# A change to a kernel

A Trainium2 kernel in Tile. Each change is traced through the code before it is run; then its result is given, and at the end why.

## The inputs

From the reference program:

~~~python
D_MODEL = 2048
BATCH = 1
SEQ = 512
DEPTH = 1
RW_HEADS = 16
RW_HEAD = 64
RW_DIM = RW_HEADS * RW_HEAD
DECAY_LORA = 96
ICLR_LORA = 96
GATE_LORA = 256
GN_EPS = 64e-5
ATT_HEADS = 16
ATT_KV_HEADS = 4
ATT_GROUP = ATT_HEADS // ATT_KV_HEADS
ATT_HEAD = 64
ATT_Q_DIM = ATT_HEADS * ATT_HEAD
ATT_KV_DIM = ATT_KV_HEADS * ATT_HEAD
WINDOW = 128
BLOCK = 128
D_FF = 5632
CONV_W = 3
RMS_EPS = 1e-6
NEG_BIG = -1e30
RW_SHIFT_COLS = 3 * RW_DIM + DECAY_LORA + ICLR_LORA + GATE_LORA
ATT_COLS = ATT_Q_DIM + 2 * ATT_KV_DIM
GATE_COLS = 2 * D_MODEL
IN_COLS = RW_SHIFT_COLS + ATT_COLS + GATE_COLS
kernel_name = "hybrid_rwkv7_swa_gated_convffn"
_drawn_inputs = setup_inputs
def setup_inputs(seed: int = 0) -> dict:
    key = jax.random.key(seed)
    ks = jax.random.split(key, 26)
    f32 = jnp.float32
    L = DEPTH
    nrm = lambda k, shape, s: jax.random.normal(k, shape, f32) * s
    return {
        "x": nrm(ks[0], (BATCH, SEQ, D_MODEL), 1.0),
        "norm1_g": 1.0 + nrm(ks[1], (L, D_MODEL), 0.02),
        "w_in": nrm(ks[2], (L, D_MODEL, IN_COLS), D_MODEL ** -0.5),
        "rw_mu": jax.random.uniform(ks[3], (L, RW_SHIFT_COLS), f32),
        "rw_w0": jax.random.uniform(ks[4], (L, RW_DIM), f32, -6.0, -1.0),
        "rw_w2": nrm(ks[5], (L, DECAY_LORA, RW_DIM), 0.1 * DECAY_LORA ** -0.5),
        "rw_a0": nrm(ks[6], (L, RW_DIM), 0.5),
        "rw_a2": nrm(ks[7], (L, ICLR_LORA, RW_DIM), ICLR_LORA ** -0.5),
        "rw_g2": nrm(ks[8], (L, GATE_LORA, RW_DIM), GATE_LORA ** -0.5),
        "rw_k_k": 0.85 + nrm(ks[9], (L, RW_DIM), 0.02),
        "rw_k_a": 1.0 + nrm(ks[10], (L, RW_DIM), 0.02),
        "rw_r_k": nrm(ks[11], (L, RW_HEADS, RW_HEAD), 0.1),
        "rw_gn_w": 1.0 + nrm(ks[12], (L, RW_DIM), 0.02),
        "rw_gn_b": nrm(ks[13], (L, RW_DIM), 0.02),
        "q_norm_g": 1.0 + nrm(ks[14], (L, ATT_HEAD), 0.02),
        "k_norm_g": 1.0 + nrm(ks[15], (L, ATT_HEAD), 0.02),
        "attn_sinks": nrm(ks[16], (L, ATT_HEADS), 0.5),
        "w_branch": nrm(ks[17], (L, RW_DIM + ATT_Q_DIM, D_MODEL), RW_DIM ** -0.5),
        "w_out": nrm(ks[18], (L, D_MODEL, D_MODEL), D_MODEL ** -0.5),
        "norm2_g": 1.0 + nrm(ks[19], (L, D_MODEL), 0.02),
        "w_up": nrm(ks[20], (L, D_MODEL, 2 * D_FF), D_MODEL ** -0.5),
        "conv_w": nrm(ks[21], (L, CONV_W, 2 * D_FF), CONV_W ** -0.5),
        "conv_b": nrm(ks[22], (L, 2 * D_FF), 0.02),
        "w_down": nrm(ks[23], (L, D_FF, D_MODEL), D_FF ** -0.5),
    }
def setup_inputs(seed=0):
    import zlib
    import numpy as np
    out = dict(_drawn_inputs(seed))
    spreads = {}
    factors = {'norm1_g': 4.031,
     'rw_w2': 64.0,
     'rw_k_k': 200.0,
     'rw_k_a': 8.0,
     'rw_gn_w': 200.0,
     'rw_gn_b': 200.0,
     'q_norm_g': 200.0,
     'k_norm_g': 200.0,
     'attn_sinks': 31.4,
     'norm2_g': 32.272,
     'conv_b': 32.296}
    for name, (base, spread) in spreads.items():
        noise = np.random.default_rng([zlib.crc32(name.encode()), seed]).standard_normal(out[name].shape)
        drawn = base * np.exp(spread * noise) if base else spread * noise
        out[name] = __import__('jax').numpy.asarray(drawn.astype(out[name].dtype))
    for name, factor in factors.items():
        out[name] = (out[name] * factor).astype(out[name].dtype)
    return out
~~~

## The kernel

This version passes the check below. Parts that the changes do not touch are left out, as marked.

~~~python
from contextlib import ExitStack
import concourse.bass as bass
import concourse.tile as tile
import numpy as np
from concourse import mybir
from concourse._compat import with_exitstack
F32 = mybir.dt.float32
F32R = mybir.dt.float32r
F16 = mybir.dt.float16
I32 = mybir.dt.int32
AF = mybir.ActivationFunctionType
ALU = mybir.AluOpType
AX = mybir.AxisListType
PSUM = bass.MemoryType.PSUM
DRAM = bass.MemoryType.DRAM
P = 128
S = 512
NT = S // P
HD = 64
C = 64
NCH = S // C
BLK = 128
WIN = 128
RMS_EPS = 1e-6
GN_EPS = 64e-5
SQE = float(np.exp(-0.5))
LEVELS = (1, 2, 4, 8, 16, 32)
SG = 4096.0
GATES_PER_PAIR = 3
# ... lines 30 to 47 left out
        for nm, n in (
            ("r", self.RW), ("k", self.RW), ("v", self.RW), ("wd", self.DL), ("ad", self.AL),
            ("gd", self.GL), ("q", self.QD), ("ka", self.KVD), ("va", self.KVD),
            ("zr", self.D), ("za", self.D),
        ):
            setattr(self, "c_" + nm, c)
            c += n
    def z_tiles(self):
        c = []
        for t in range(self.NKV):
            c += [self.c_ka + t * P, self.c_va + t * P]
        c += [self.c_q + t * P for t in range(self.NQ)]
        c += [self.c_wd, self.c_ad] + [self.c_gd + t * P for t in range(self.GL // P)]
        for p in range(self.NP):
            c += [getattr(self, "c_" + n) + p * P for n in "krv"]
        return c + [self.c_zr + t * P for t in range(2 * self.NK)]
CONST_PARTS = (
# ... lines 65 to 68 left out
CONST_AT = {}
# ... lines 70 to 73 left out
NCONST = _at
def shape_constants():
    out = np.zeros((P, NCONST), np.float32)
    def put(nm, a):
        o, n = CONST_AT[nm]
        out[:, o : o + n] = a
# ... lines 80 to 83 left out
    both = np.concatenate([s < t, s < t, s <= t, s <= t], axis=1)
    at_home = np.tile(np.repeat((i // C)[:, None] == np.arange(2)[None, :], C, axis=1), 2)
# ... lines 86 to 94 left out
    same = si // C == ti // C
# ... lines 96 to 102 left out
PROWS = {}
def param_rows(d):
    rows, at = {}, 0
    for nm, n in (
        ("mu", 3 * d.NP), ("a0", d.NP), ("k_k", d.NP), ("k_a", d.NP), ("r_k", d.NP), ("gn_w", d.NP),
        ("gn_b", d.NP), ("n1g", d.NK), ("n2g", d.NK), ("mugd", d.GL // P), ("muwd", 1), ("muad", 1),
        ("qg", 1), ("kg", 1),
    ):
        rows[nm] = at
        at += n
    assert at <= P
    return rows
@with_exitstack
def block_kernel(ctx: ExitStack, tc: tile.TileContext, d: Dims, a: dict, out: bass.AP):
    nc = tc.nc
    act, dve, pool, pe, sync = nc.scalar, nc.vector, nc.gpsimd, nc.tensor, nc.sync
    NK, NP, NQ, NKV, NF = d.NK, d.NP, d.NQ, d.NKV, d.NF
    const = ctx.enter_context(tc.tile_pool(name="const", bufs=1))
    dram = ctx.enter_context(tc.tile_pool(name="scratch", bufs=1, space=DRAM))
    o_rw_d = [dram.tile([P, S], F32, name=f"o_rw_d{p}") for p in range(NP)]
    o_at_d = dram.tile([d.QD, S], F32, name="o_at_d")
    gate_d = dram.tile([2 * d.D, S], F32, name="gate_d")
    x1_d = dram.tile([S, d.D], F32, name="x1_d")
    DH = d.D // 2
    NB = {"o": NK // 4, "dn": NF // 4}
    right_d = {w: [dram.tile([7, P, 2, S // 2], F32, name=f"h_{w}{j}") for j in range(n)] for w, n in NB.items()}
    sum_d = {w: {m: [dram.tile([2, P, DH], F32, name=f"{m}_{w}{j}") for j in range(n)] for m in ("s1", "s2", "s3", "s4")}
             for w, n in NB.items()}
    ident = const.tile([P, P], F32, name="ident")
    sync.dma_start(ident, a["cst"][:, :P])
    ncv = 2 * NF
    par = const.tile([P, P + 4 * ncv], F32, name="par")
    abc = ExitStack()
    cstp = abc.enter_context(tc.tile_pool(name="cstp", bufs=1))
    cst = cstp.tile([P, NCONST - P], F32, name="cst")
    omu = cstp.tile([P, P], F32, name="omu")
    xd = a["x"]
    GF = 4
    BIG = max(NK * S, 4 * GF * S)
    big1 = abc.enter_context(tc.tile_pool(name="big1", bufs=1))
    xin = ExitStack()
    p0 = xin.enter_context(tc.tile_pool(name="x0", bufs=1))
    xt = [p0.tile([P, d.D], F32, name=f"xi{t}") for t in range(NT)]
    for t in range(NT):
        sync.dma_start(xt[t], xd[t * P : (t + 1) * P])
    K = {nm: cst[:, o - P : o - P + n] for nm, (o, n) in CONST_AT.items() if o}
    PR = param_rows(d)
    pcol = par[:, :P]
    cw = par[:, P:].rearrange("p (j n) -> p j n", j=4)
    sinkb = cstp.tile([P, d.HQ], F32, name="sinkb")
    half = cstp.tile([P, 3, NP], F32, name="half")
    qgs = cstp.tile([P, 1], F32, name="qgs")
    def col(nm, i=0):
        return pcol[:, PR[nm] + i : PR[nm] + i + 1]
    def rsqrt_small(pl, ss, scale, eps, mx=None):
        n = ss.shape[-1]
        tl = [pl.tile([P, 8], F32, name=f"rq{i}", tag=f"rq{i}", bufs=2)[:, :n] for i in range(3)]
# ... lines 160 to 173 left out
    def free(ins):
        return ins
    def split(hi, lo, src, pin=free):
        pin(act.activation(hi, src, AF.Copy))
        pin(dve.tensor_tensor(lo, src, hi.bitcast(F32) if hi.dtype == F32R else hi, op=ALU.subtract))
    def quarter(w, src, c):
        return sum_d[w][src][c] if isinstance(src, str) else a["w_" + w][src[0], src[1], 2 * c : 2 * c + 2]
# ... lines 181 to 188 left out
    def sums_along():
        if not jobs:
            return lambda: None
        w, (n, first, second), c, q = jobs.pop(0)
        dst = sum_d[w][n][c][q]
        pin(sync.dma_start(dst, quarter(w, first, c)[q], max_dma_last_dim=4096))
        return lambda: pool.dma_start(dst, quarter(w, second, c)[q], accum_op=ALU.add, max_dma_last_dim=4096)
    wp = {"n": 0, "step": 3}
    def open_weights(stack, nraw, nhl, side):
        wp["raw"] = stack.enter_context(tc.tile_pool(name="wraw", bufs=nraw, side=side, reuse_waits="tile"))
        wp["hl"] = stack.enter_context(tc.tile_pool(name="whl", bufs=nhl, side=side, reuse_waits="tile"))
    def load_w(src, pl=None, bufs=None, pin=free):
        nk, ncol = src.shape[1:]
        n = nk * ncol
        raw = wp["raw"].tile([P, 512], F32, name="raw", tag="raw")[:, :n].rearrange("p (k c) -> p k c", c=ncol)
        wp["last"] = sync.dma_start(raw, src)
        hi, lo = ((pl or wp["hl"]).tile([P, 512], F32R, name=nm, tag=nm, bufs=bufs)[:, :n].rearrange("p (k c) -> p k c", c=ncol)
                  for nm in ("whi", "wlo"))
        pin(act.activation(hi, raw, AF.Copy))
        pin(dve.tensor_tensor(lo, raw, hi.bitcast(F32), op=ALU.subtract))
# ... lines 209 to 214 left out
    def project(acc, src, xhi, xlo):
        nk = src.shape[1]
        for k0 in range(0, nk, 4):
            n = min(4, nk - k0)
            whi, wlo = load_w(src[:, k0 : k0 + n])
            for j in range(n):
                k = k0 + j
                first, last = k == 0, k == nk - 1
                pe.matmul(acc, whi[:, j], xhi[:, k], start=first, stop=False)
                pe.matmul(acc, whi[:, j], xlo[:, k], start=False, stop=False)
                pe.matmul(acc, wlo[:, j], xhi[:, k], start=False, stop=last)
# ... lines 226 to 231 left out
    def big(pl, nm, tag, dt=F32R):
        return pl.tile([P, BIG], dt, name=nm, tag=tag)
    def by_k(t, n=NK):
        return t[:, : n * S].rearrange("p (k s) -> p k s", s=S)
    pa = ExitStack()
    open_weights(pa, 4, 4, "right")
    if True:
# ... lines 239 to 241 left out
        accp = pa.enter_context(tc.tile_pool(name="accA", bufs=3, space=PSUM, side="right", reuse_waits="tile"))
        heads = [accp.tile([P, S], F32, name="acc", tag="acc") for _ in range(2)]
        first = dict(zip((d.c_ka, d.c_va), heads))
        with tc.tile_pool(name="x0_ps", bufs=5, space=PSUM) as ps0:
            ssum = p0.tile([P, NT], F32, name="ssum")
            HT = NT // 2
            for t in range(NT):
                sq = p0.tile([P, d.D], F32, name="sqx", tag="sqx", bufs=1)
                act.activation(sq, xt[t], AF.Square, accum_out=ssum[:, t : t + 1])
            def scales(h):
                return rsqrt_small(p0, ssum[:, h * HT : (h + 1) * HT], 1.0 / d.D, RMS_EPS)
            def scaled(h, t, r, eng):
                x = xt[h * HT + t]
                if eng is dve:
                    pin(dve.tensor_scalar(x, x, r[:, t : t + 1], None, op0=ALU.mult))
                else:
                    pin(act.activation(x, x, AF.Copy, scale=r[:, t : t + 1]))
            def columns(h, k):
                hs = slice(h * HT * P, (h + 1) * HT * P)
                ps = ps0.tile([P, HT * P], F32, name="ps_x", tag="x")
                for t in range(HT):
                    pin(pe.transpose(ps[:, t * P : (t + 1) * P], xt[h * HT + t][:, k * P : (k + 1) * P], ident))
                g = col("n1g", k)
                pin(act.activation(xhi[:, k, hs], ps, AF.Identity, scale=g))
                pin(dve.scalar_tensor_tensor(xlo[:, k, hs], ps, g, xhi[:, k, hs].bitcast(F32), op0=ALU.mult, op1=ALU.subtract))
            def weights(i, k):
                ws[i].append(load_w(zt[(d.c_ka, d.c_va)[i]][:, k : k + 4], p0, 2 * NK // 4, pin))
            def half_mm(i, h, k):
                hs = slice(h * HT * P, (h + 1) * HT * P)
                whi, wlo = (w[:, k % 4] for w in ws[i][k // 4])
                for j, (l, r) in enumerate(((whi, xhi), (whi, xlo), (wlo, xhi))):
                    pin(pe.matmul(heads[i][:, hs], l, r[:, k, hs], start=h == 0 and k + j == 0,
                                  stop=k == NK - 1 and j == 2, skip_group_check=True))
# ... lines 275 to 299 left out
        def ztile(c0):
            if c0 in first:
                return first.pop(c0)
            acc = accp.tile([P, S], F32, name="acc", tag="acc")
            project(acc, zt[c0], xhi, xlo)
            return acc
        gp = pa.enter_context(tc.tile_pool(name="gate", bufs=1, side="right"))
        gates = list(range(2 * NK))
        def emit_gate():
            if not gates:
                return
            i = gates.pop(0)
            acc = ztile(d.c_zr + i * P)
            g = gp.tile([P, S], F32, name="gt", tag="gt")
            act.activation(g, acc, AF.Tanh, scale=0.5)
            act.dma_start(gate_d[i * P : (i + 1) * P], g)
        def head_stats(ps, sq):
            dst = ps[:, 0 : 2 * NT].rearrange("p (h t) -> p t h", h=2)
            for t in range(NT):
                pe.matmul(dst[:, t], sq[:, t * P : (t + 1) * P], K["sel2"], start=True, stop=True)
        def head_rows(pl, ps, rs, tag="lg", bufs=1):
            pe.transpose(ps[0 : 2 * NT, 0:P], rs, ident)
            sm = pl.tile([2 * NT, P], F32, name="rsT", tag="rsT", bufs=2)
            dve.tensor_copy(sm, ps[0 : 2 * NT, 0:P])
            rd = dram.tile([2 * NT, P], F32, name="rsd", tag="rsd", bufs=4)
            sync.dma_start(rd, sm)
            rb = pl.tile([P, S], F32, name="rsb", tag=tag, bufs=bufs)
            src = rd.rearrange("(h t) c -> h (t c)", h=2)
            for h in range(2):
                sync.dma_start(rb[h * HD : (h + 1) * HD], src[h : h + 1].to_broadcast([HD, S]))
            return rb
        with ExitStack() as pt:
            ap_ = pt.enter_context(tc.tile_pool(name="att", bufs=1, reuse_waits="tile"))
            sps = pt.enter_context(tc.tile_pool(name="sc_ps", bufs=1, space=PSUM, reuse_waits="tile"))
            mps = pt.enter_context(tc.tile_pool(name="mi_ps", bufs=3, space=PSUM, reuse_waits="tile"))
            def small():
                return mps.tile([P, S], F32, name="mi", tag="mi")
            unscaled = []
            def finish():
                if unscaled:
                    dst, z, rb, then = unscaled.pop()
                    pin(dve.tensor_tensor(dst, z, rb, op=ALU.mult))
                    then()
            def qk_norm(acc, gain, dst, then=lambda: None):
                z = ap_.tile([P, S], F32, name="zq", tag="zq", bufs=3)
                dve.tensor_scalar(z, acc, gain, None, op0=ALU.mult)
                sq = ap_.tile([P, S], F32, name="sqq", tag="sqq", bufs=2)
                act.activation(sq, acc, AF.Square)
                ps = small()
                head_stats(ps, sq)
                rs = rsqrt_small(ap_, ps[:, 0 : 2 * NT], 1.0 / HD, RMS_EPS)
                rb = head_rows(ap_, small(), rs, bufs=2)
                finish()
                unscaled.append((dst, z, rb, then))
            NHK = d.KVD // HD
            khl = [[ap_.tile([P, S], F32R, name=f"k{e}{h}") for e in ("hi", "lo")] for h in range(NHK)]
            vt = ap_.tile([P, NT, d.KVD], F32, name="vt")
            for t in range(NKV):
                acc = ztile(d.c_ka + t * P)
                kn = ap_.tile([P, S], F32, name="kn", tag="kn", bufs=2)
                def copies(t=t, kn=kn):
                    parts = [ap_.tile([P, S], F32R, name=f"kn{e}", tag=f"kn{e}") for e in ("hi", "lo")]
                    split(*parts, kn)
                    for h in range(2):
                        for i, part in enumerate(parts):
                            for e in range(2):
                                pool.dma_start(khl[2 * t + h][i][e * HD : (e + 1) * HD].bitcast(F32),
                                               part[h * HD : (h + 1) * HD].bitcast(F32))
                qk_norm(acc, col("kg"), kn, copies)
                acc = ztile(d.c_va + t * P)
                vf = ap_.tile([P, S], F32, name="vf", tag="zq", bufs=3)
# ... lines 371 to 375 left out
            GQ = d.HQ // NHK
            def queries(g):
                qn = []
                for j in range(GQ // 2):
                    acc = ztile(d.c_q + (g * GQ // 2 + j) * P)
                    q = ap_.tile([P, S], F32, name="qn", tag="qn", bufs=2)
                    st = [ap_.tile([P, S], F32R, name=f"q{e}{j}", tag=f"q{e}{j}", bufs=2) for e in range(2)]
                    def stacked(q=q, st=st):
                        for e in range(2):
                            own, other = (slice(x * HD, (x + 1) * HD) for x in (e, 1 - e))
                            act.activation(st[e][own], q[own], AF.Copy)
                            dve.tensor_tensor(st[e][other], q[own], st[e][own].bitcast(F32), op=ALU.subtract)
# ... lines 388 to 391 left out
            for g in range(NHK):
# ... lines 393 to 398 left out
                oT = ap_.tile([P, GQ // 2, S], F32, name="oT", tag="oT", bufs=2)
                for n in range(NT):
# ... lines 401 to 403 left out
                    scp = [sps.tile([P, GQ // 2, 2 * BLK], F32, name=f"scp{e}", tag=f"scp{e}") for e in range(2)]
# ... lines 405 to 409 left out
                    sc = ap_.tile([P, GQ, 2 * BLK], F32, name="sc", tag="sc", bufs=2)
                    pr_ = ap_.tile([P, GQ, 2 * BLK], F32, name="pr", tag="pr", bufs=2)
# ... lines 412 to 415 left out
                    st = ap_.tile([P, 4, GQ], F32, name="st", tag="st", bufs=2)
# ... lines 417 to 428 left out
                    pT = ap_.tile([P, 2, GQ, BLK], F32, name="pT", tag="pT", bufs=2)
# ... lines 430 to 443 left out
                    ot = ap_.tile([P, GQ, HD], F32, name="ot", tag="ot", bufs=2)
# ... lines 445 to 451 left out
        with ExitStack() as pr:
            lp = pr.enter_context(tc.tile_pool(name="lora", bufs=1, reuse_waits="tile"))
            zp_ = pr.enter_context(tc.tile_pool(name="zpad", bufs=1, reuse_waits="tile"))
            bd = pr.enter_context(tc.tile_pool(name="bd", bufs=1, reuse_waits="tile"))
            wk = pr.enter_context(tc.tile_pool(name="wk", bufs=1, reuse_waits="tile"))
            blk = pr.enter_context(tc.tile_pool(name="blk_ps", bufs=3, space=PSUM, reuse_waits="tile"))
            chn = pr.enter_context(tc.tile_pool(name="chn_ps", bufs=2, space=PSUM, reuse_waits="tile"))
            zpads = []
            for i in range(2):
                z = zp_.tile([P, S + 1], F32, name=f"zpad{i}")
                pool.memset(z[:, 0:1], 0.0)
                zpads.append(z)
            def shifted(acc, mucol, dst, i):
                z = zpads[i]
                act.activation(z[:, 1:], acc, AF.Identity, scale=pcol[:, mucol : mucol + 1])
                dve.scalar_tensor_tensor(dst, acc, omu[:, mucol : mucol + 1], z[:, 0:S], op0=ALU.mult, op1=ALU.add)
            def wtile(tag, bufs=1):
                return wk.tile([P, S], F32, name=tag, tag=tag, bufs=bufs)
            def bulk():
                return blk.tile([P, S], F32, name="bulk", tag="bulk")
            NG = d.GL // P
            thw = lp.tile([P, S], F32, name="thw")
            ads = lp.tile([P, 1 + NG, S], F32, name="ads")
# ... lines 475 to 491 left out
            def bdtile(nm):
                t = bd.tile([P, NCH, P], F32, name=nm)
                pool.memset(t[0:C, :, C:P], 0.0)
                pool.memset(t[C:P, :, 0:C], 0.0)
                return t
            BX = bdtile("BX")
            BKK = bd.tile([P, NCH, P], F32, name="BKK")
            BAR = bd.tile([P, NCH, 2, 2, C], F32, name="BAR")
            pool.memset(BAR[0:C, :, :, 1], 0.0)
            pool.memset(BAR[C:P, :, :, 0], 0.0)
            MO, MD = (bd.tile([P, NCH, P], F32, name=n) for n in ("MO", "MD"))
            KD = bdtile("KD")
            SS, UU, VV, KV = (bd.tile([P, NCH, C], F32, name=n) for n in ("SS", "UU", "VV", "KV"))
            Et = bd.tile([P, NCH, C + 1], F32, name="Et")
            pool.memset(Et[:, :, 0:1], 1.0)
            going = bd.tile([P, S // 2], F32, name="going")
            pool.memset(going, 1.0)
            pool.memset(going.rearrange("p (n c) -> p n c", c=C)[:, :, 0:1], 0.0)
            AI = bd.tile([P, 2, NCH, P], F16, name="AI")
            BT = bd.tile([P, 2, NCH, P], F16, name="BT")
            def r3(ap, c=C):
                return ap.rearrange("p (n c) -> p n c", c=c)
            HV = ((0, C), (C, P))
            def fill(dst, src3, eng=None):
                for i, (lo, hi) in enumerate(HV):
                    if i == 0:
                        act.activation(dst[lo:hi, :, lo:hi], src3[lo:hi], AF.Copy)
                    else:
                        dve.tensor_copy(dst[lo:hi, :, lo:hi], src3[lo:hi])
            def lora(ps, w, lo, hi):
                for i in range(lo, hi):
                    pe.matmul(ps, w[:, i], ads[:, i], start=i == lo, stop=i == hi - 1)
            def early(p):
                wl = lp.tile([P, 2 + NG, P], F32, name="wl", tag="wl", bufs=2)
# ... lines 526 to 573 left out
            def late(p, st):
# ... lines 575 to 577 left out
                for h, (lo, hi) in enumerate(HV):
                    ol, oh = HV[1 - h]
                    hs = slice(lo, hi)
                    dve.tensor_tensor(BKK[hs, :, lo:hi], kb3[hs], Ei3[hs], op=ALU.mult)
                    dve.tensor_tensor(BKK[hs, :, ol:oh], k23[hs], Ei3[hs], op=ALU.mult)
                    dve.scalar_tensor_tensor(BAR[hs, :, 0, h], kk3[hs], -1.0, Eex[hs], op0=ALU.mult, op1=ALU.mult)
                    dve.tensor_tensor(BAR[hs, :, 1, h], rz3[hs], Ein[hs], op=ALU.mult)
                ee = wk.tile([P, NCH], F32, name="ee", tag="ee")
                act.activation(ee, Et[:, :, C], AF.Copy)
                XIW = wk.tile([P, 4, NCH, C], F16, name="XIW", tag="rhl")
                X = XIW[:, 0:2]
                CH = C // 2
                IW = XIW[:, 2].rearrange("p n (e c) -> p n e c", e=2)
                tt = wk.tile([P, NCH, C], F32, name="tt", tag="dd")
                HN = NCH // 2
                def mb(nm, n, h=None):
                    m = K[nm] if h is None else K[nm][h[0] : h[1]]
                    return m.unsqueeze(1).to_broadcast([m.shape[0], n, m.shape[-1]])
                BKE = wk.tile([P, NCH, P], F32, name="BKE", tag="BKE")
                dve.tensor_tensor(BKE, BKK, ee.unsqueeze(2).to_broadcast([P, NCH, P]), op=ALU.mult)
                OA = wk.tile([P, NCH, P], F32, name="OA", tag="ko")
                for n0 in range(0, NCH, 2):
                    ps = bulk()
                    for j in range(2):
                        pe.matmul(ps[:, j * 4 * C : (j + 1) * 4 * C], BKK[:, n0 + j],
                                  BAR[:, n0 + j].rearrange("p a h c -> p (a h c)"), start=True, stop=True)
                    pq = ps.rearrange("p (n a c) -> p n a c", n=2, a=2)
                    for t, a, nm in ((BX, 0, "own"), (OA, 0, "other"), (MD, 1, "own"), (MO, 1, "other")):
                        dve.tensor_tensor(t[:, n0 : n0 + 2], pq[:, :, a], mb(nm, 2)[:, :, a * P : (a + 1) * P], op=ALU.mult)
                for g in range(2):
                    ns = slice(g * HN, (g + 1) * HN)
                    for h, (lo, hi) in enumerate(HV):
                        dve.tensor_tensor(tt[lo:hi, ns], BX[lo:hi, ns, lo:hi], mb("m1", HN, (lo, hi)), op=ALU.mult)
                    dve.tensor_tensor(tt[:, ns], tt[:, ns], mb("istack", HN), op=ALU.add)
                    split(X[:, 0, ns], X[:, 1, ns], tt[:, ns])
                    ps = bulk().rearrange("p (n c) -> p n c", c=P)
                    for j in range(HN):
                        pe.transpose(ps[:, j], BX[:, g * HN + j], ident)
                    at_ = wk.tile([P, HN, P], F32, name="at_", tag="at_")
                    dve.scalar_tensor_tensor(at_, ps, SG, mb("idsg", HN), op0=ALU.mult, op1=ALU.add)
                    split(AI[:, 0, ns], AI[:, 1, ns], at_)
                    act.activation(BX[0:C, ns, 0:C], tt[0:C, ns], AF.Copy, scale=1.0 / SG)
                    dve.tensor_scalar(BX[C:P, ns, C:P], tt[C:P, ns], 1.0 / SG, None, op0=ALU.mult)
                    for i in range(2):
                        dve.tensor_tensor(BT[:, i, ns], AI[:, i, ns], mb("t1bd", HN), op=ALU.mult)
                def bulk_mm(dst, l, r):
                    ps = bulk()
                    for n in range(NCH):
                        pe.matmul(r3(ps)[:, n], l(n), r(n), start=True, stop=True)
                    act.activation(dst, r3(ps), AF.Copy)
                ps = bulk()
                for t in range(NT):
                    ts = slice(t * P, (t + 1) * P)
                    pe.transpose(ps[:, ts], vz[:, ts], ident)
                vm = wk.tile([P, NCH], F32, name="vm", tag="vm")
                dve.reduce_sum(vm, r3(ps), axis=AX.X)
                dve.tensor_scalar(vm, vm, -1.0 / HD, None, op0=ALU.mult)
                for a, (fl, fh) in enumerate(HV):
                    for h in range(2):
                        ol, oh = HV[1 - h]
                        dve.tensor_tensor(VV[ol:oh, a::2], r3(ps)[fl:fh, h::2],
                                          vm[fl:fh, h::2].unsqueeze(2).to_broadcast([C, NT, C]), op=ALU.add)
                GV = wk.tile([P, NCH, C], F32, name="GV", tag="yt")
                bulk_mm(GV, lambda n: OA[:, n], lambda n: VV[:, n])
                for g in range(2):
                    ns = slice(g * HN, (g + 1) * HN)
                    ps = bulk().rearrange("p (n c) -> p n c", c=P)
                    for j in range(HN):
                        pe.transpose(ps[:, j], BKE[:, g * HN + j], ident)
                    if g == 0:
                        KO = wk.tile([P, NCH, P], F32, name="KO", tag="ko")
                        pool.memset(KO[0:C, :, 0:C], 0.0)
                        pool.memset(KO[C:P, :, C:P], 0.0)
                    for h, (lo, hi) in enumerate(HV):
                        ol, oh = HV[1 - h]
                        act.activation(KD[lo:hi, ns, lo:hi], ps[lo:hi, :, lo:hi], AF.Copy)
                        act.activation(KO[lo:hi, ns, ol:oh], ps[lo:hi, :, ol:oh], AF.Copy)
                bulk_mm(KV, lambda n: KO[:, n], lambda n: VV[:, n])
                def mm3(wt, both, high):
                    ps = bulk()
                    p4 = ps.rearrange("p (n e c) -> p n e c", n=NCH, e=2)
                    for n in range(NCH):
                        pe.matmul(ps[:, n * C : (n + 1) * C], wt[:, 0, n], both(n), start=True, stop=True)
                        pe.matmul(p4[:, n, 0], wt[:, 1, n], high(n), start=False, stop=True, skip_group_check=True)
                    t = wk.tile([P, NCH, C], F32, name="half_", tag="dd")[:, :, :CH]
                    act.activation(t, p4[:, :, 1], AF.Copy)
                    dve.tensor_tensor(t, t, p4[:, :, 0], op=ALU.add)
                    return t
                for m in LEVELS[1:]:
                    last = m == LEVELS[-1]
                    def altered(x):
                        return x.rearrange("p n (b a m) -> p n b a m", a=2, m=m)[:, :, :, 1]
                    def by_block(x):
                        return x.rearrange("p n (b m) -> p n b m", m=m)
                    xa = X.rearrange("p e n (b a m) -> p e n b a m", a=2, m=m)[:, :, :, :, 1]
                    t = mm3(AI, lambda n: xa[:, :, n], lambda n: xa[:, 0, n])
                    dve.tensor_tensor(by_block(t), by_block(t), altered(mb(f"m{m}", NCH)), op=ALU.mult)
                    split(IW[:, :, 0], IW[:, :, 1], t)
# ... lines 676 to 688 left out
                for n in range(NCH):
                    if n:
                        ps = chn.tile([P, C], F32, name="psG", tag="chn")
                        pe.matmul(ps, BAR[:, n, 0].rearrange("p h c -> p (h c)"), SS[:, n], start=True, stop=True)
                        G = wk.tile([P, C], F32, name="G", tag="G", bufs=2)
                        dve.tensor_tensor(G, GV[:, n], ps, op=ALU.add)
                    else:
                        G = GV[:, 0]
                    ps = chn.tile([P, C], F32, name="psU", tag="chn")
                    pe.matmul(ps, BX[:, n], G, start=True, stop=True)
                    act.activation(UU[:, n], ps, AF.Copy)
                    if n == NCH - 1:
                        break
                    if n:
                        dve.scalar_tensor_tensor(KV[:, n], SS[:, n], ee[:, n : n + 1], KV[:, n], op0=ALU.mult, op1=ALU.add)
                    ps = chn.tile([P, C], F32, name="psS", tag="chn")
                    pe.matmul(ps, KD[:, n], UU[:, n], start=True, stop=True)
                    dve.tensor_tensor(SS[:, n + 1], KV[:, n], ps, op=ALU.add)
                ps = bulk()
                for n in range(NCH):
                    dst = r3(ps)[:, n]
                    pe.matmul(dst, MO[:, n], VV[:, n], start=True, stop=False)
                    pe.matmul(dst, MD[:, n], UU[:, n], start=False, stop=n == 0)
                    if n:
                        pe.matmul(dst, BAR[:, n, 1].rearrange("p h c -> p (h c)"), SS[:, n], start=False, stop=True)
                yt = wk.tile([P, NCH, C], F32, name="yt", tag="yt")
                act.activation(yt, r3(ps), AF.Copy)
                return ag, bon, yt
            def final(p, st):
                ag, bon, yt = st
                sq = wk.tile([P, NCH, C], F32, name="gn", tag="gn")
                act.activation(sq, yt, AF.Square)
                ss = wk.tile([P, NCH], F32, name="ssy", tag="ssy")
                dve.reduce_sum(ss, sq, axis=AX.X)
                rs = rsqrt_small(wk, ss, 1.0 / HD, GN_EPS)
                yd = wk.tile([P, NT, 2, C], F32, name="yd", tag="ko")
                for a, (al, ah) in enumerate(HV):
                    for h, (lo, hi) in enumerate(HV):
                        dve.tensor_tensor(yd[al:ah, :, h], yt[lo:hi, a::2],
                                          rs[lo:hi, a::2].unsqueeze(2).to_broadcast([C, NT, C]), op=ALU.mult)
                ps = bulk()
                for t in range(NT):
# ... lines 731 to 746 left out
        xbp = xbs.enter_context(tc.tile_pool(name="xb", bufs=1, reuse_waits="tile"))
        tb = xbs.enter_context(tc.tile_pool(name="tb", bufs=4, reuse_waits="tile"))
        rhi, rlo = (xbp.tile([P, NP, S], F32R, name=f"r{e}") for e in ("hi", "lo"))
        with tc.tile_pool(name="ain", bufs=1, side="right", reuse_waits="tile") as ainp:
            ain = [ainp.tile([P, NQ // 2, S], F32, name=f"ain{i}") for i in range(2)]
            rin = [ainp.tile([P, S], F32, name=f"rin{i}") for i in range(NP)]
# ... lines 753 to 770 left out
    x1p = x1s.enter_context(tc.tile_pool(name="x1", bufs=1, side="right", reuse_waits="tile"))
    x1q = ExitStack()
    x1r = x1q.enter_context(tc.tile_pool(name="x1r", bufs=1, side="right", reuse_waits="tile"))
    xq = {(i, j): (x1r if (i, j) == (0, 1) else x1p).tile([P, NT // 2, DH], F32, name=f"x{i}{j}")
          for i in range(2) for j in range(2)}
    def x1(t, cs):
        i, j = cs.start // DH, t // (NT // 2)
        return xq[i, j][:, t % (NT // 2), cs.start - i * DH : cs.stop - i * DH]
    tcx = ExitStack()
    tcp = tcx.enter_context(tc.tile_pool(name="tcp", bufs=1, side="right", reuse_waits="tile"))
    KH = NK // 2
    TH = S // 2
    NQW = DH // S
    xyx = ExitStack()
    px = xyx.enter_context(tc.tile_pool(name="psX", bufs=1, space=PSUM, reuse_waits="tile"))
    RIGHT_AT = {"b11": 0, "b21": 1, "b22": 2, "t1": 3, "t3": 4, "t2": 5, "t4": 6}
    def factors(dst, even, odd, part, pin=free):
        h11, h12, h21, h22 = (x[:, j * TH : (j + 1) * TH] for x in (even, odd) for j in range(2))
        t1, t3, t2, t4 = (dst[:, i] for i in range(4))
        if part == 0:
            pin(dve.tensor_tensor(t1, h11, h12, op=ALU.subtract))
            pin(dve.tensor_tensor(t3, h22, h12, op=ALU.subtract))
        else:
            pin(dve.scalar_tensor_tensor(t2, t1, -1.0, h22, op0=ALU.mult, op1=ALU.subtract))
            pin(dve.scalar_tensor_tensor(t4, t2, -1.0, h21, op0=ALU.mult, op1=ALU.subtract))
    def store_factors(eng, w, pair, even, odd, tq, pin=free):
        c, q = divmod(pair, 2)
        dst = right_d[w][c]
        pin(eng.dma_start(dst[0, :, q], even[:, :TH]))
        pin(eng.dma_start(dst[1:3, :, q].rearrange("n p s -> p n s"), odd.rearrange("p (n s) -> p n s", s=TH)))
        pin(eng.dma_start(dst[3:7, :, q].rearrange("n p s -> p n s"), tq))
    hps = ExitStack()
    hp = hps.enter_context(tc.tile_pool(name="hhlC", bufs=3, side="right", reuse_waits="tile"))
    wp["step"] = 12
    with ExitStack() as pbb:
        open_weights(pbb, 4, 4, "left")
        accp = pbb.enter_context(tc.tile_pool(name="accB", bufs=4, space=PSUM, side="right", reuse_waits="tile"))
        mp = pbb.enter_context(tc.tile_pool(name="mt", bufs=2, side="right", reuse_waits="tile"))
        XC = NT * d.D // NK
# ... lines 810 to 813 left out
        for m, i in order:
            hi, lo, r0, n, gi = parts[i]
            second = m in g
            if not second:
                g[m] = tb.tile([P, 2, S], F32, name="gin", tag="gin")
# ... lines 819 to 824 left out
            acc = accp.tile([P, S], F32, name="acc", tag="acc")
# ... lines 826 to 834 left out
            if second:
                dve.tensor_tensor(g[m][:, 0], g[m][:, 0], g[m][:, 1], op=ALU.add)
                if m % 2:
                    mt = [g[m + e][:, 0] for e in (-1, 0)]
                    tq = mp.tile([P, 4, TH], F32, name="tq", tag="tq")
# ... lines 840 to 844 left out
    PRODUCTS = (
# ... lines 846 to 853 left out
    hlp = ctx.enter_context(tc.tile_pool(name="hlD", bufs=3, reuse_waits="tile"))
    rwp = ctx.enter_context(tc.tile_pool(name="rawD", bufs=6, reuse_waits="tile"))
    WC = KH * P
    def raw_tile(nm="raw", n=6):
        return rwp.tile([P, WC], F32, name=nm, tag=nm, bufs=n)
    def banks(pl, nm):
        return [[pl.tile([P, S], F32, name=f"{nm}{t}{q}") for q in range(NQW)] for t in range(NT // 2)]
    def fetch(w, i, c, pl, pin=free):
        hr = pl.tile([P, 2, TH], F32, name="hraw", tag="hraw")
        pin(sync.dma_start(hr, right_d[w][c][RIGHT_AT[PRODUCTS[i][3]]]))
        hhi, hlo = (pl.tile([P, 2, TH], F32R, name=f"h{e}", tag=f"h{e}") for e in ("hi", "lo"))
        return lambda: split(hhi, hlo, hr, pin), hhi, hlo
    def steps_of(w, i, acc, c, pl, got=None):
# ... lines 867 to 870 left out
        for q in range(2):
            wr = raw_tile()
            sync.dma_start(wr, quarter(w, src, c)[q])
            whi, wlo = (hlp.tile([P, WC], F32R, name=f"w{e}", tag=f"w{e}") for e in ("hi", "lo"))
# ... lines 875 to 899 left out
    bqp = upx.enter_context(tc.tile_pool(name="bqA", bufs=1, reuse_waits="tile"))
    bq = {n: [bqp.tile([P, KH, TH], F32R, name=f"{n}{i}") for i in range(2)] for n in ("b11", "b21")}
    NCC = d.D // S
    ssp = tcp.tile([P, NT, NCC], F32, name="ssp")
    q11, q12, q21, q22 = (xq[i, j] for i in range(2) for j in range(2))
    tpx = ExitStack()
    def row_done(i, t, cc, cs):
        sq = sqp.tile([P, S], F32, name="sqc", tag="sqc", bufs=2)
        act.activation(sq, x1(t, cs), AF.Square, accum_out=ssp[:, t, cc : cc + 1])
        (act if i == 6 else pool).dma_start(x1_d[t * P : (t + 1) * P, cs], x1(t, cs))
    def norm_scale(h):
        ss = tcp.tile([P, NT // 2], F32, name=f"ss{h}")
        dve.reduce_sum(ss, ssp[:, 2 * h : 2 * h + 2], axis=AX.X)
        return rsqrt_small(tcp, ss, 1.0 / d.D, RMS_EPS)
    def normalise(h):
        r = norm_scale(h)
        for i in range(2):
            for t in range(NT // 2):
                part = xq[i, h][:, t]
                if t:
                    act.activation(part, part, AF.Copy, scale=r[:, t : t + 1])
                else:
                    dve.tensor_scalar(part, part, r[:, t : t + 1], None, op0=ALU.mult)
    def diagonals(h):
        r = norm_scale(h)
        dg = [tcp.tile([P, P], F32, name=f"dg{t}") for t in range(NT // 2)]
        for t in range(NT // 2):
            dve.tensor_scalar(dg[t], ident, r[:, t : t + 1], None, op0=ALU.mult)
        return dg
    def transposed(tps, i, q, dg=None):
        pss = []
        for k in range(KH):
            if k % 2 == 0:
                pss.append(tps.tile([P, 2, TH], F32, name="ps_t", tag="tp"))
# ... lines 934 to 946 left out
    def halves(t):
        return t.rearrange("p (a k) s -> p a (k s)", a=2)
    def split_q(n, q):
        hi, lo = (halves(x) for x in bq[n])
        act.activation(hi, q, AF.Copy)
        dve.tensor_tensor(lo, q, hi.bitcast(F32), op=ALU.subtract)
    us = []
    dve.tensor_scalar(cw[:, 0:3, NF:], cw[:, 0:3, NF:], -1.0, None, op0=ALU.mult)
    NPRE = 4
    class Block:
        def __init__(self, f):
            self.f, self.w, self.hl = f, {}, {}
        def load(self, n):
            f, w = self.f, self.w
            at = {"p11": (0, 0), "p12": (0, 1), "a11": (0, 0), "a12": (0, 1), "s3": (0, 0), "s1": (1, 0), "a22": (1, 1)}
            w[n] = raw_tile("a11", 2) if n in ("a11", "p11") else raw_tile()
            sync.dma_start(w[n], a["w_up"][(f, *at[n])])
            if n in ("s3", "s1"):
                pool.dma_start(w[n], a["w_up"][f, 1, int(n == "s1")], accum_op=ALU.add)
        def sums(self, n):
            w = self.w
            if n in ("P6", "P3"):
                t = w["a11"]
                pin(dve.tensor_tensor(t, t, w["s1" if n == "P6" else "a12"], op=ALU.add))
        def parts(self, n):
            one = "ap"[self.f < NPRE]
            t = self.w[{"P1": one + "11", "P2": one + "12", "P7": "s3", "P6": "a11", "P5": "s1", "Q4": "a22", "P3": "a11"}[n]]
            hi, lo = (hlp.tile([P, WC], F32R, name=f"w{e}", tag=f"w{e}") for e in ("hi", "lo"))
            pin(act.activation(hi, t, AF.Copy))
            pin(dve.tensor_tensor(lo, t, hi.bitcast(F32), op=ALU.subtract))
            self.hl[n] = hi, lo
        def mm(self, n):
            if n == "P1":
                x = ups.tile([P, S], F32, name="X", tag="X")
                self.X = x[:, :TH]
                self.Z = x[:, TH:] if self.f < NPRE else upy.tile([P, S], F32, name="Z", tag="Y")[:, :TH]
            if n == "P7":
                self.Y = upy.tile([P, S], F32, name="Y", tag="Y")[:, :TH]
# ... lines 985 to 993 left out
        def out(self, n):
            X, Y, Z = self.X, getattr(self, "Y", None), self.Z
            if n == "P7":
                return
            if n == "P1" and self.f < NPRE:
                self.t1 = up.tile([P, TH], F32, name="t1", tag="t1", bufs=NPRE)
# ... lines 1000 to 1010 left out
        def conv(self, part):
# ... lines 1012 to 1014 left out
            if part < 4:
# ... lines 1016 to 1018 left out
                if j == 0:
                    self.c = getattr(self, "c", {})
                    t = self.c[i] = upc.tile([P, S], F32, name=f"c{i}", tag=f"c{i}", bufs=3 - i)
# ... lines 1022 to 1030 left out
            else:
                if part == 5:
                    self.tq = upc.tile([P, 4, TH], F32, name="tq", tag="tq", bufs=2)
                factors(self.tq, B[f - 1].c[0], self.c[0], part - 5, pin)
        def keep(self):
            store_factors(act, "dn", self.f // 2, B[self.f - 1].c[0], self.c[0], self.tq, pin)
    B = [Block(f) for f in range(NF)]
# ... lines 1038 to 1058 left out
    def issue_loads():
        while queue and (queue[0][2] is None or queue[0][2] in ready):
            f, n, _ = queue.pop(0)
            B[f].load(n)
    later = []
    def some_later(n):
        for _ in range(n):
            if later:
                later.pop(0)()
    def prep(i, n=1):
        if i < len(steps):
            f, nm = steps[i]
            B[f].sums(nm)
            some_later(1)
            B[f].parts(nm)
            some_later(n - 1)
            ready.add((f, nm))
            issue_loads()
        else:
            some_later(n)
# ... lines 1079 to 1091 left out
    with tc.tile_pool(name="sqp", bufs=1, side="right", reuse_waits="tile") as sqp:
        yx = ExitStack()
        py = yx.enter_context(tc.tile_pool(name="psY", bufs=1, space=PSUM, side="right", reuse_waits="tile"))
        acc = {"X": banks(px, "X"), "Y": banks(py, "Y")}
        for i in range(len(PRODUCTS)):
            nm = PRODUCTS[i][0]
            last = i == len(PRODUCTS) - 1
            if last:
                yx.close()
                tps = tpx.enter_context(tc.tile_pool(name="tpD", bufs=4, space=PSUM, side="right", reuse_waits="tile"))
# ... lines 1102 to 1117 left out
    bqp = upx.enter_context(tc.tile_pool(name="bqB", bufs=1, reuse_waits="tile"))
    bq.update({n: [bqp.tile([P, KH, TH], F32R, name=f"{n}{i}") for i in range(2)] for n in ("b22", "t1", "t3", "t2", "t4")})
    up = upx.enter_context(tc.tile_pool(name="upw", bufs=1, side="left", reuse_waits="tile"))
    psx = ExitStack()
    ups = psx.enter_context(tc.tile_pool(name="upps", bufs=4, space=PSUM, reuse_waits="tile"))
# ... lines 1123 to 1140 left out
    upy = psx.enter_context(tc.tile_pool(name="uppy", bufs=4, space=PSUM, side="right", reuse_waits="tile"))
# ... lines 1142 to 1151 left out
    upu = upx.enter_context(tc.tile_pool(name="upu", bufs=1, side="left", reuse_waits="tile"))
    for i in range(2):
        u = upu.tile([P, 2, S + 2], F32, name=f"u{i}")
# ... lines 1155 to 1157 left out
    upc = upcx.enter_context(tc.tile_pool(name="upc", bufs=1, side="right", reuse_waits="tile"))
    hp0 = upcx.enter_context(tc.tile_pool(name="hhl0", bufs=1, side="right", reuse_waits="tile"))
# ... lines 1160 to 1170 left out
    def row_out(i, t, cc, cs):
        (sync if cc % 2 else act).dma_start(out[t * P : (t + 1) * P, cs], xa[:, t, cs])
    with ExitStack() as pd:
        pxy = pd.enter_context(tc.tile_pool(name="psD", bufs=1, space=PSUM, reuse_waits="tile"))
        acc = {n: banks(pxy, n) for n in "XY"}
        for i in range(len(PRODUCTS)):
            nm = PRODUCTS[i][0]
            for c in range(NB["dn"]):
                if i == 0 and c == 1:
# ... lines 1180 to 1184 left out
                    hp0 = pd.enter_context(tc.tile_pool(name="hhl", bufs=3, reuse_waits="tile"))
                    xp = pd.enter_context(tc.tile_pool(name="xacc", bufs=1, reuse_waits="tile"))
                    xa = xp.tile([P, NT, d.D], F32, name="xa")
# ... lines 1188 to 1191 left out
_INS = ["x", "w_in", "rw_w0", "rw_w2", "rw_a2", "rw_g2", "attn_sinks", "w_branch", "w_out", "w_up", "w_down"]
_ALL = _INS + [
# ... lines 1194 to 1201 left out
    def put(nm, x):
        x = np.asarray(x).reshape(-1)
        w = P if x.size % P == 0 else x.size
        rows[pr[nm] : pr[nm] + x.size // w, :w] = x.reshape(-1, w)
    mu, at = v["rw_mu"], 0
    for nm, n in (("mu", 3 * d.RW), ("muwd", d.DL), ("muad", d.AL), ("mugd", d.GL)):
        put(nm, mu[at : at + n])
        at += n
    for nm, k in (("a0", "rw_a0"), ("k_k", "rw_k_k"), ("k_a", "rw_k_a"), ("r_k", "rw_r_k"), ("gn_w", "rw_gn_w"),
                  ("gn_b", "rw_gn_b"), ("n1g", "norm1_g"), ("n2g", "norm2_g")):
        put(nm, v[k])
    for nm, k in (("qg", "q_norm_g"), ("kg", "k_norm_g")):
# ... lines 1214 to 1217 left out
    def tiles(w, cols):
        return np.stack([w[:, c : c + P].reshape(-1, P, P).transpose(1, 0, 2).reshape(P, -1) for c in cols])
    arrays["w_z"] = tiles(arrays.pop("w_in"), d.z_tiles())
    for nm, src in (("w_o", "w_out"), ("w_dn", "w_down")):
# ... lines 1222 to 1238 left out
def build(nc, arrays, d):
    aps = {
        k: nc.dram_tensor(f"in_{k}_dram", v.shape, mybir.dt.from_np(v.dtype), kind="ExternalInput").ap()
        for k, v in arrays.items()
    }
    out = nc.dram_tensor("out_0_dram", (S, d.D), F32, kind="ExternalOutput").ap()
    with tile.TileContext(nc) as tc:
        block_kernel(tc, d, aps, out)
def kernel(**inputs):
    import concourse.bacc as _bacc
    from concourse.bass_utils import run_bass_kernel_spmd as _run
    nc = _bacc.Bacc("TRN2", target_bir_lowering=False, num_devices=1)
    arrays, d = prepare(inputs)
    build(nc, arrays, d)
    r = _run(nc, [{f"in_{k}_dram": v for k, v in arrays.items()}], core_ids=[0])
    return r.results[0]["out_0_dram"].reshape(np.shape(inputs["x"]))
~~~

## The check

Each version is built for the chip and then run in the instruction-level simulator with its race detector on. The run must end, and the outputs must be finite and agree with the reference within bounds. A version can fail by a data race, a semaphore race, a deadlock, NaN or inf, wrong values, a read of memory that it has not written, or a refusal by the build. The simulator fills memory that was never written with NaN and refuses most reads of bytes that still belong to an earlier tile. Tile gives a tile its slot at its first write; tiles of one tag take their slots in the order in which the code first writes them, while other ready work may be reordered; a deadlock over slots is found when the kernel is built.

## Change 1, to the kernel above

~~~diff
--- before.py
+++ after.py
@@ -620,10 +620,14 @@
                     dve.tensor_scalar(BX[C:P, ns, C:P], tt[C:P, ns], 1.0 / SG, None, op0=ALU.mult)
                     for i in range(2):
                         dve.tensor_tensor(BT[:, i, ns], AI[:, i, ns], mb("t1bd", HN), op=ALU.mult)
+                def quarters(dst, l, r, other, start, stop):
+                    for h, (lo, hi) in enumerate(HV):
+                        rl, rh = HV[1 - h if other else h]
+                        pe.matmul(dst[lo:hi], l[rl:rh, lo:hi], r[rl:rh], start=start, stop=stop, skip_group_check=True)
                 def bulk_mm(dst, l, r):
                     ps = bulk()
                     for n in range(NCH):
-                        pe.matmul(r3(ps)[:, n], l(n), r(n), start=True, stop=True)
+                        quarters(r3(ps)[:, n], l(n), r(n), True, True, True)
                     act.activation(dst, r3(ps), AF.Copy)
                 ps = bulk()
                 for t in range(NT):
@@ -707,10 +711,10 @@
                 ps = bulk()
                 for n in range(NCH):
                     dst = r3(ps)[:, n]
-                    pe.matmul(dst, MO[:, n], VV[:, n], start=True, stop=False)
-                    pe.matmul(dst, MD[:, n], UU[:, n], start=False, stop=n == 0)
+                    quarters(dst, MO[:, n], VV[:, n], True, True, False)
+                    quarters(dst, MD[:, n], UU[:, n], False, False, n == 0)
                     if n:
-                        pe.matmul(dst, BAR[:, n, 1].rearrange("p h c -> p (h c)"), SS[:, n], start=False, stop=True)
+                        quarters(dst, BAR[:, n, 1].rearrange("p h c -> p (h c)"), SS[:, n], False, False, True)
                 yt = wk.tile([P, NCH, C], F32, name="yt", tag="yt")
                 act.activation(yt, r3(ps), AF.Copy)
                 return ag, bon, yt
~~~

### Trace

1. The hunks.
- Hunk 1 adds `quarters`: for each half h, one matmul into `dst[lo:hi]` with `l[rl:rh, lo:hi]` and `r[rl:rh]`, so K=64 and M=64. `bulk_mm` calls it with other=True for GV (OA, VV) and KV (KO, VV). Tag "bulk", pool `blk_ps`, one [128, 512] fp32 bank per tile.
- Hunk 2 turns the three output matmuls (MO·VV, MD·UU, BAR·SS) into `quarters` calls, with other=True, False, False, all into one `bulk()` tile.

2. Are the operands legal? `HV = ((0, 64), (64, 128))`.
- other=True, h=0: the output starts at partition 0, and l and r both start at 64.
- other=True, h=1: the output starts at 64, and l and r start at 0.
- other=False gives (0, 0) and (64, 64).
The Trainium skill, "TensorE: Matmul & The Clock Gate", states that the row tile comes from the start partition of lhsT and rhs and the column tile from the output's start, at 0/32/64/96. All four positions qualify. Operands are fp32 in SBUF and the outputs are 64 fp32 columns in PSUM, so legality holds.

3. Are the dropped blocks zero?
- KO: the memsets clear `KO[0:C, :, 0:C]` and `KO[C:P, :, C:P]`, and the copies fill `KO[lo:hi, ns, ol:oh]`. For h=0 the call reads KO[64:128, n, 0:64], a filled off-diagonal block. This matches other=True.
- BAR: `BAR[0:C, :, :, 1]` and `BAR[C:P, :, :, 0]` are zeroed, and `BAR[hs, :, 1, h]` is written. Under "p (h c)" this is block diagonal, which matches other=False.
- OA and MO carry mask "other", MD carries "own". `at_home` marks row half equal to column half, but the lines that build the two masks in shape_constants are left out. The printed lines show no mismatch.
Every read is a subset of the bytes read before, so no unwritten memory is touched.

4. Are all output bytes written? For each n the two halves cover partitions 0..127 and columns n·64..n·64+63. With n = 0..7 this fills all 512 columns before `act.activation(dst, r3(ps), AF.Copy)`.

5. Do the written-bits survive? The Trainium skill, "PSUM — Partial Sum Buffer", states that a first matmul clears the bits, not the data, over its bank in the quadrants it writes, and that matmuls complete in program order. Trip n=0 of hunk 2:
- a: MO h=0, rows 64:128, output 0:64, start. It clears quadrants 0 and 1.
- b: MO h=1, rows 0:64, output 64:128, start. It clears quadrants 2 and 3 only, so the bits from a stay set.
- c: MD h=0, rows 0:64, output 0:64. It adds onto a.
- d: MD h=1, rows 64:128, output 64:128. It adds onto b.
At n=4 the starts clear the bits of columns 0..255, whose groups are finished and whose data stays. At n=7 the BAR pair adds as e and f. Taken in order, the sums are right.

6. Do two row tiles meet in one bank and quadrant? The PSUM page states that different row tiles must not access the same bank at once, that software has to synchronise them, and that two such writes of one tiling mode to one bank × quadrant raise the collision error. The TensorE page says matmuls on distinct row groups run concurrently, starting a few ns apart. Completing in order therefore does not exclude overlap.
- `bulk_mm`: quadrants 0 and 1 always receive row tile 64, and quadrants 2 and 3 always receive row tile 0. Within a quadrant the row tile never changes. Neighbours h=0 and h=1 are different row tiles in one bank but in disjoint quadrants. This breaks the rule as stated per bank, though not the measured per-quadrant form.
- Hunk 2: a (row tile 64) and c (row tile 0) both write partitions 0:64, columns 0:64 of one bank, with only b between them. b (row tile 0) and d (row tile 64) do the same on partitions 64:128. Across trips, c or e (row tile 0) is followed by the next a (row tile 64) in quadrants 0 and 1.

7. Does any line order these pairs? Tile gives two TensorE instructions queue order only, which does not suffice across row tiles. The change gives no separate PSUM tile per row tile, since every call uses the single `ps = bulk()`. No dependency is added, and `skip_group_check=True` orders nothing. For n=0, c waits on `UU[:, 0]`, written at the start of the chain, and that wait is not a wait on a. The old code used full 128-row matmuls, where this pairing could not arise.

8. Remaining places. No tile, tag or pool changes, so space and slot order are unchanged, and the doubled matmul count adds no cycle.

9. Weighing. Values, coverage and legality close in steps 2 to 5. The unordered writes from different row tiles into one bank are in the instruction stream on every schedule: per bank already in `bulk_mm` for GV, and per bank × quadrant at a and c in the output loop. The forecast is a PSUM bank conflict reported as a data race. A pass or a refusal at build is less likely.

Verdict before the run: it fails with a data race (chance of passing: 27 in 100).

### Result

The version failed with a data race.

~~~text
PsumBankConflict: PSUM bank conflict (core 0): PE WRITE(bulk_3997) and the earlier PE WRITE(bulk_3997) both use PSUM bank 2, partitions 0-31, and nothing orders them: the earlier instruction is PE instruction #2157 and engine PE is only synchronized with PE instructions through #2153. PSUM collision: two Tensor Engine matmuls from different row tiles (stationary operands at SBUF partitions 0 and 64, tiling mode 64x64) write the same PSUM bank quadrant (partitions 0-63 and 0-63) without ordering. The PE array runs different row tiles of one tiling mode concurrently; on trn2 this is NRT error 1004 (PSUM_COLLISION) at 4 or more fp32 columns per matmul and silently wrong sums at 1-2 columns.
Prior Instruction I-4000 :  PE Matmult out=[dt.float32@bulk_3997_set:[[512, 64], [1, 64]]] in=[dt.float32@UU_3171_set:[[512, 64], [1, 64]], dt.float32@MD_3166_set:[[1024, 64], [1, 64]]] start_tensor_calc=False stop_tensor_calc=True tile_size=(64, 64) tile_position=(0, 0) 
Current Instruction I-4002 :  PE Matmult out=[dt.float32@bulk_3997_set+64:[[512, 64], [1, 64]]] in=[dt.float32@VV_3172_set+32832:[[512, 64], [1, 64]], dt.float32@MO_3165_set+65664:[[1024, 64], [1, 64]]] start_tensor_calc=True stop_tensor_calc=False tile_size=(64, 64) tile_position=(64, 0) 
~~~

## Trying a fix

Step 6 found this fault in its cross-trip form: I-4000 is `MD` with `UU` at trip n=0 (row tile 0), I-4002 is `MO` with `VV` at n=1 (row tile 64), both on partitions 0-63 of bulk_3997. `MO` needs its own bank.

~~~diff
--- before.py
+++ after.py
@@ -709,13 +709,13 @@
                     pe.matmul(ps, KD[:, n], UU[:, n], start=True, stop=True)
                     dve.tensor_tensor(SS[:, n + 1], KV[:, n], ps, op=ALU.add)
+                yt = wk.tile([P, NCH, C], F32, name="yt", tag="yt")
+                bulk_mm(yt, lambda n: MO[:, n], lambda n: VV[:, n])
                 ps = bulk()
                 for n in range(NCH):
                     dst = r3(ps)[:, n]
-                    quarters(dst, MO[:, n], VV[:, n], True, True, False)
-                    quarters(dst, MD[:, n], UU[:, n], False, False, n == 0)
+                    quarters(dst, MD[:, n], UU[:, n], False, True, n == 0)
                     if n:
                         quarters(dst, BAR[:, n, 1].rearrange("p h c -> p (h c)"), SS[:, n], False, False, True)
-                yt = wk.tile([P, NCH, C], F32, name="yt", tag="yt")
-                act.activation(yt, r3(ps), AF.Copy)
+                dve.tensor_tensor(yt, yt, r3(ps), op=ALU.add)
                 return ag, bon, yt
             def final(p, st):
~~~

Each quadrant of either bank now receives one row tile only: 64 then 0 for `MO`, 0 then 64 for `MD` and `BAR`. `MD` starts its own groups, and the vector add restores the sum with one PSUM input. Two of the three "bulk" slots are live together, and `yt` still waits for `GV` in its shared slot; neither wait closes a cycle in the printed lines. A hidden slot or ordering fault is the remaining risk, and a pass is likely. Chance of passing: 85 in 100.

The patched version passed the check.

The run confirms that the conflict is gone and that the second "bulk" tile and the earlier `yt` find their slots; the patched version was not run on a chip. The patch cures the fault: within each bank, a quadrant now sees one row tile. All split matmuls stay. Given up is the accumulation of all three products in one PSUM group: the MO product is copied out and joined by a vector add.

## Why change 1 failed

The rule that decides the case is in the message and in the Trainium skill, "PSUM — Partial Sum Buffer": different row tiles of one tiling mode must not write one bank × quadrant unsynchronised, which on trn2 raises the collision error at 4 or more fp32 columns. These matmuls write 64, so a run on a chip is open to that error. Before the change they spanned all 128 rows, so there were no separate row tiles to run concurrently.

The trace in hindsight. The verdict was right. Step 6 decided it, and it listed the reported pair: c (row tile 0) followed by the next a (row tile 64) in quadrants 0 and 1. The pair a then c of n=0, named first, has the same form but is not the one reported. The run got past c of n=0 with no report, so the claim of steps 7 and 9 that a and c stand unordered on every schedule is not borne out, and the message does not show why that pair passed. Step 7 overlooked that a wait need not name a to order it: matmuls complete in program order, so a wait on the result of a matmul queued after a covers a as well. Step 9 placed the conflict at a and c, while the report places it at c and the next a.

The per-bank doubt about `bulk_mm` is settled for the checker only: GV ran before the report, since `UU[:, 0]` depends on it, and the patched version keeps both halves in one bank and passes. Step 3 rested on mask lines left out of shape_constants. The patched version keeps the blocks that the change reads, and its outputs agree with the reference, which supports that step.

To carry over. When a matmul is split into row tiles that write one PSUM bank, list the operands' start partition for each output half across all calls and trips; a bank quadrant written from two different row tiles of one tiling mode with only queue order between them is a collision.
